# A change to a kernel

A Trainium2 kernel in Tile. Each change is traced through the code before it is run; then its result is given, and at the end why.

## The inputs

From the reference program:

~~~python
D_MODEL = 1024
BATCH = 1
SEQ = 512
DEPTH = 1
N_HEADS = 8
N_KV_HEADS = 2
HEAD_DIM = 64
GQA_GROUP = N_HEADS // N_KV_HEADS
ATTN_DIM = N_HEADS * HEAD_DIM
KV_DIM = N_KV_HEADS * HEAD_DIM
WINDOW = 128
ATTN_BLOCK = 128
ROT_DIM = HEAD_DIM // 4
ROPE_THETA = 500000.0
CONV_DIM = D_MODEL // 2
CONV_WIDTH = 3
SPLIT_SIZES = (ATTN_DIM, KV_DIM, KV_DIM, CONV_DIM, CONV_DIM, CONV_DIM, D_MODEL, D_MODEL)
PROJ_WIDTH = sum(SPLIT_SIZES)
SPLIT_POINTS = tuple(int(v) for v in np.cumsum(SPLIT_SIZES)[:-1])
N_GROUPS = 4
EXPERTS_PER_GROUP = 8
N_EXPERTS = N_GROUPS * EXPERTS_PER_GROUP
TOP_K = 2
D_FF_EXPERT = D_MODEL // 4
MOE_BLOCK = 128
NORM_EPS = 1e-6
MASK_VALUE = -1e30
DEPTH_2 = 2
GRID_W = 64
Q_BLOCK = 128
ROPE_THETA_2 = 10000.0
EPS = 1e-6
A_HEADS = 8
A_KV_HEADS = 2
B_HEADS = 8
B_Q_RANK = 384
B_KV_RANK = 256
B_NOPE = 64
B_ROPE = 32
B_V = 64
C_HEADS = 16
C_WIN_ROWS = 8
C_WIN_COLS = 16
D_FF = 4 * D_MODEL
A_Q = A_HEADS * HEAD_DIM
A_KV = A_KV_HEADS * HEAD_DIM
def setup_inputs(seed=0):
    out = dict(first_inputs(seed))
    for name, value in second_inputs(seed + 1).items():
        if name != "x":
            out[name + "_2"] = value
    return out
def setup_inputs(seed=0):
    import zlib
    import numpy as np
    out = dict(_drawn_inputs(seed))
    spreads = {}
    factors = {'q_norm_g': 7.567,
     'k_norm_g': 8.0,
     'attn_sink': 8.0,
     'b_router_group': 7.907,
     'b_router_expert': 5.142,
     'norm_mix_2': 4.155,
     'ev_a_q_norm_2': 8.0,
     'ev_a_k_norm_2': 8.0,
     'ev_b_q_norm_2': 8.0,
     'ev_b_kv_norm_2': 8.0,
     'od_rpb_2': 7.115}
    for name, (base, spread) in spreads.items():
        noise = np.random.default_rng([zlib.crc32(name.encode()), seed]).standard_normal(out[name].shape)
        drawn = base * np.exp(spread * noise) if base else spread * noise
        out[name] = __import__('jax').numpy.asarray(drawn.astype(out[name].dtype))
    for name, factor in factors.items():
        out[name] = (out[name] * factor).astype(out[name].dtype)
    return out
~~~

## The kernel

This version passes the check below. Parts that the changes do not touch are left out, as marked.

~~~python
from contextlib import ExitStack
import numpy as np
import concourse.bass as bass
import concourse.tile as tile
from concourse import mybir
F32 = mybir.dt.float32
F32R = mybir.dt.float32r
BF = mybir.dt.bfloat16
I32 = mybir.dt.int32
AF = mybir.ActivationFunctionType
OP = mybir.AluOpType
AX = mybir.AxisListType
T = 512
D = 1024
# ... lines 15 to 18 left out
NSPL = 4
SPL = 512
class Row:
    def __init__(self, tiles):
        self.tiles = tiles
        self.w = tiles[0].shape[1]
    def __getitem__(self, ix):
        a, b = ix[1].start, ix[1].stop
        return self.tiles[a // self.w][ix[0], a % self.w:b - a // self.w * self.w]
class Core:
    def __init__(self, ctx, tc, aps):
# ... lines 30 to 32 left out
        self.slab = ctx.enter_context(tc.tile_pool(name="slab", bufs=1))
        self.wp = ctx.enter_context(tc.tile_pool(name="wp", bufs=1))
        self.xs = ctx.enter_context(tc.tile_pool(name="xs", bufs=1, side="right"))
        self.wr = ctx.enter_context(tc.tile_pool(name="wr", bufs=1, side="right"))
        self.tmp = ctx.enter_context(tc.tile_pool(name="tmp", bufs=1, side="right"))
# ... lines 38 to 45 left out
        self.cur = 0
# ... lines 47 to 56 left out
    def add_job(self, ap, blocks, split=True, ring=0):
        j = len(self.jobs)
        self.jobs.append((ap, ring))
        gs, off = [], 0
        for w, n in blocks:
# ... lines 62 to 65 left out
            while n:
                k = min(n, SPL // w)
# ... lines 68 to 72 left out
    def _dma(self, most=None, queue=None):
        queue = queue or self.nc.sync
        while self.n_dma < (most or len(self.jobs)):
            ap, ring = self.jobs[self.n_dma]
            r = self.rings[ring]
# ... lines 78 to 81 left out
            if isinstance(t, Row):
# ... lines 83 to 93 left out
    def _split(self, upto):
        nc = self.nc
        while self.n_split < len(self.groups) and self.n_split <= upto:
            j, off, n, w, split, last = self.groups[self.n_split]
            if not split or j not in self.raw:
                break
            r = self.raw[j][:, off:off + n]
            if self.n_split in self.keep:
                h, l = self.keep[self.n_split]
            else:
                h = self.wp.tile([128, SPL], F32R, name="wh", tag="wh", bufs=NSPL)
                l = self.wp.tile([128, SPL], F32R, name="wl", tag="wl", bufs=NSPL)
            nc.scalar.copy(h[:, :n], r)
            self.spl[self.n_split] = (h, l)
            self.lows.append((self.n_split, l[:, :n], r, h[:, :n], j if last else None))
            self.n_split += 1
    def _lows(self, upto=None):
        while self.lows and (upto is None or self.lows[0][0] <= upto):
            _, l, r, h, j = self.lows.pop(0)
            self.nc.vector.tensor_sub(l, r, h)
            if j is not None:
                self._free(j)
    def blk_w(self, ahead=NSPL - 1):
        g = self.cur
        j, off, n, w, split, last = self.groups[g]
        self._lows()
        if self.blk_off == 0:
            self._split(g + ahead)
            self._lows(g)
# ... lines 123 to 125 left out
        if self.blk_off == n:
            del self.spl[g]
            self.cur += 1
            self.blk_off = 0
        return h[:, o:o + w], l[:, o:o + w]
    def take_raw(self):
        j = self.groups[self.cur][0]
        self.cur += 1
        self.n_split = self.cur
# ... lines 135 to 145 left out
    def pool(self, es, name, side="left"):
        return es.enter_context(self.tc.tile_pool(name=name, bufs=1, side=side, reuse_waits="tile"))
    def bank(self, tag="acc"):
        bufs = {"acc": 2, "S": 3, "T": 2, "O": 1}[tag]
        return self.ps.tile([128, 512], F32, name="ps" + tag, tag=tag, bufs=bufs)
    def t512(self, dt=F32, tag="t", bufs=7, pool=None):
        return (pool or self.tmp).tile([128, 512], dt, name=tag, tag=tag, bufs=bufs)
    def run(self, main):
        n = 0.0
        for _ in main:
# ... lines 156 to 176 left out
    def step(self):
        if self.side:
            try:
                next(self.side[0])
            except StopIteration:
                self.side.pop(0)
    def mm3(self, acc, wh, wl, xh, xl, first, last):
        nc = self.nc
        nc.tensor.matmul(acc, wh, xh, start=first, stop=False)
        nc.tensor.matmul(acc, wh, xl, start=False, stop=False)
        nc.tensor.matmul(acc, wl, xh, start=False, stop=last)
    def block(self, nk, xh, xl, acc, first=True, last=True, x0=0, ahead=NSPL - 1):
        for k in range(nk):
            wh, wl = self.blk_w(ahead)
            self.mm3(acc[:wh.shape[1]], wh, wl, xh[:, x0 + k], xl[:, x0 + k],
# ... lines 192 to 240 left out
    def few(self, shape, dt=F32):
        n = int(np.prod(shape))
        t = self.tmp.tile([128, 40], dt, name="few", tag="few", bufs=12)[:, :n]
# ... lines 244 to 251 left out
    def norm_tokens(self, s, n=D):
# ... lines 253 to 260 left out
        return self.rstd(t[:, :m], m, n)
    def rstd(self, t, m, n):
        a = self.few((m,))
        self.nc.vector.tensor_scalar(a, t, 1.0 / n, EPS, op0=OP.mult, op1=OP.add)
        r = self.tmp.tile([128, 4], F32, name="rcol", tag="rcol", bufs=3)[:, :m]
# ... lines 266 to 275 left out
    def row_tile(self, cols):
        out = self.tmp.tile([128, T], F32, name="rstd", tag="rstd", bufs=1)
# ... lines 278 to 281 left out
    def norm_begin(self, g0):
        H = self.slab.tile([128, NB, T], F32R, name="xh", tag="H")
        L = self.slab.tile([128, NB, T], F32R, name="xl", tag="L")
        s = self.tmp.tile([128, T], F32, name="ss", tag="ss", bufs=1)
# ... lines 286 to 289 left out
    def square(self, s, x, d, dve=False):
# ... lines 291 to 293 left out
        q = self.t512()[:, :x.shape[1]]
# ... lines 295 to 322 left out
def ffn(c, X, H, L, s, finish, halves=False):
    nc = c.nc
    c.mark("ffn")
    with c.tc.tile_pool(name="ffn", bufs=1, reuse_waits="tile") as pool:
        us = {}
        st = {}
        def evac(acc, uh, ul):
            r = c.t512()
            r2 = c.t512()
            u = c.t512()
# ... lines 333 to 356 left out
        def down(ch):
            uh, ul = us.pop(ch)
            for d in range(NB):
                acc = c.bank()
                yield from c.block(FC, uh, ul, acc)
                nc.vector.tensor_add(X[:, d], acc, X[:, d])
                if ch == 7:
                    finish(d)
        def down_halves():
            uh, ul = us.pop(7)
            ws = []
            for half in range(2):
                sl = slice(half * 256, half * 256 + 256)
                for d in range(NB):
                    acc = c.bank("S")[:, :256]
                    for f in range(FC):
                        if half == 0:
                            ws.append(c.blk_w())
                        c.mm3(acc, *ws[FC * d + f], uh[:, f, sl], ul[:, f, sl], f == 0, f == FC - 1)
# ... lines 376 to 378 left out
        def main():
            yield from up(0)
            for ch in range(8):
                if ch < 7:
                    yield from up(ch + 1)
                    yield from down(ch)
                elif halves:
                    yield from down_halves()
                else:
                    yield from down(7)
        if halves:
            keep = pool.tile([128, 2, 4, SPL], F32R, name="keep")
# ... lines 391 to 394 left out
def final(c, X, out):
# ... lines 396 to 399 left out
    def block(d, half):
        if not s:
            t = c.tmp.tile([128, T], F32, name="ss", tag="ss", bufs=1)
# ... lines 403 to 412 left out
    def scale(half, g):
        sl = slice(half * 256, half * 256 + 256)
        y = c.t512().rearrange("p (d t) -> p d t", t=256)
# ... lines 416 to 435 left out
def lay_ffn(up, down):
    u = blocks(up, 32, 8).transpose(2, 1, 0, 3).reshape(32, 128, 1024)
    dn = blocks(down, 8, 32)
    jobs = []
    order = []
    for ch in range(8):
        a = u[ch * 4:ch * 4 + 4].reshape(2, 2, 128, 1024).transpose(0, 2, 1, 3).reshape(2, 128, 2048)
        b = dn[ch * 4:ch * 4 + 4].transpose(2, 1, 0, 3).reshape(2, 4, 128, 512).transpose(0, 2, 1, 3).reshape(2, 128, 2048)
        order.append((a, b))
    jobs.append(order[0][0])
    for ch in range(8):
        if ch < 7:
            jobs.append(order[ch + 1][0])
        jobs.append(order[ch][1])
    return np.concatenate(jobs)
class Heads:
    def __init__(self, c, n, cos, sin, mask):
        self.c, self.n, self.cos, self.sin, self.mask = c, n, cos, sin, mask
        self.bank = c.bank("O")
    def take(self, acc, g, b, write):
        c, nc = self.c, self.c.nc
        z = c.t512(tag="z", bufs=4, pool=c.at)
        q = c.t512()
# ... lines 459 to 462 left out
        def turn():
            t1 = c.t512()
            t2 = c.t512()
# ... lines 466 to 499 left out
def v_tokens(c, acc, V, rcol):
    nc = c.nc
    vz = c.t512()
# ... lines 503 to 526 left out
def pairs_attn(c, units, scores, scale, pv, sink=None, lag=2, ready=None):
# ... lines 528 to 542 left out
    def t_step(u, hh, i):
# ... lines 544 to 546 left out
        p = d["p"].pop((hh, i))
        kbs = pv.kbs(i)
        t = c.bank("T")
        for m, kb in enumerate(kbs):
            o = pv.order(i, m) * 128
# ... lines 552 to 569 left out
    def f_step(u):
        d = st.pop(u)
        t = c.bank("T")
        c.pair_rows(d["rs"], t, pv.pieces)
        rb = c.t512()
# ... lines 575 to 585 left out
    while n < len(steps) or turns or ends or end:
# ... lines 587 to 595 left out
        if old:
            exps.pop(0)()
        c.scored = n == len(steps) and not exps
        if end is None and ends and c.now >= ends[0][0] + 3:
            end = f_step(ends.pop(0)[1])
# ... lines 601 to 608 left out
        if ripe and not (pv.busy and turns[0][1][1] == 1):
            x = turns.pop(0)[1]
# ... lines 611 to 615 left out
        elif not did:
# ... lines 617 to 634 left out
class WindowPV:
    def __init__(self, c, V, vcol, oh, ol, room):
        self.c, self.V, self.vcol, self.oh, self.ol, self.room = c, V, vcol, oh, ol, room
# ... lines 638 to 641 left out
    def order(self, i, m):
# ... lines 643 to 645 left out
    def alloc(self, u, hh):
        return self.room[(2 * u + hh) % 3]
# ... lines 648 to 661 left out
    def out(self, u, o, rb):
        t = self.c.t512()
# ... lines 664 to 681 left out
def window(c):
# ... lines 683 to 685 left out
    H = c.slab.tile([128, NB, T], F32R, name="xh", tag="H")
    L = c.slab.tile([128, NB, T], F32R, name="xl", tag="L")
# ... lines 688 to 693 left out
    for d in range(NB):
        g0 = GAINS["norm1"] + d
        c.split(xin[:, d], H[:, d], L[:, d], G[:, g0:g0 + 1])
        if d % 2 == 0:
            c._split(d // 2)
            c._lows()
    es1, es2, es3 = ExitStack(), ExitStack(), ExitStack()
    pool2 = c.pool(es1, "win2", "right")
    qst = pool2.tile([128, 4, 2, T], F32R, name="qst")
    oh, ol = qst[:, :, 0], qst[:, :, 1]
    chl = pool2.tile([128, 8, T], F32R, name="chl", tag="sga")
# ... lines 705 to 715 left out
    room = [pool.tile([128, 12, 128], F32, name="pt%d" % i) for i in range(3)]
    sq = pool.tile([128, 8], F32, name="sq")
    for i, r in enumerate(room):
# ... lines 719 to 742 left out
    def attn():
        yield from pairs_attn(c, range(4), scores, lambda u, hh, i: st["f"][:, i, 2 * u + hh:2 * u + hh + 1],
                              WindowPV(c, V, lambda u, hh: u // 2 * 64, oh, ol, room),
# ... lines 746 to 748 left out
    def evac(acc, out=None):
        z = c.t512(tag="z2", bufs=4, pool=pool2) if out is None else out
        nc.vector.tensor_mul(z, acc, st["rstd"])
        return z
    def conv(j, x, y):
        u = c.t512()
        cv = c.t512()
# ... lines 756 to 765 left out
    def gate(j, cv, z):
        co = c.t512()
# ... lines 768 to 770 left out
    def stats():
        s4 = c.few((4,))
        nc.vector.tensor_add(s4, sq[:, 0::2], sq[:, 1::2])
        st["rcol"] = c.rstd(s4, 4, D)
    def rows():
        st["rstd"] = c.row_tile(st["rcol"])
# ... lines 777 to 785 left out
    def main():
# ... lines 787 to 791 left out
        for m in range(6):
# ... lines 793 to 801 left out
            elif m == 5:
# ... lines 803 to 806 left out
        for j in range(4):
# ... lines 808 to 814 left out
            gate(j, cv, zs[2])
        z = c.t512()
# ... lines 817 to 827 left out
        for d in range(NB):
            acc = c.bank()
            yield from c.block(8, H, L, acc)
            if d == 0:
                st["sga"] = pool2.tile([128, 8, T], F32, name="sga", tag="sga")
# ... lines 833 to 845 left out
    def main2():
        for d in range(NB):
            acc = c.bank()
            yield from c.block(4, oh, ol, acc)
            t = c.t512()
            t2 = c.t512()
# ... lines 852 to 864 left out
def load_res(c, xr, res):
    for d, t in xr.items():
        c.nc.gpsimd.dma_start(t, res(d))
# ... lines 868 to 881 left out
        yield from c.block(7, mh, ml, accs[d], last=False)
# ... lines 883 to 885 left out
    X, xr = start()
    for acc in accs:
        yield from c.block(1, mh, ml, acc, first=False, x0=7)
# ... lines 889 to 915 left out
def l0(c, nn, accs, res, norm):
# ... lines 917 to 920 left out
    pool2 = c.pool(es, "ev2")
    qa = pool2.tile([128, 4, 2, T], F32R, name="qa")
    ob = pool2.tile([128, 4, 2, T], F32R, name="ob")
    es1 = ExitStack()
    pool = c.pool(es1, "ev")
    c.at, c.pbufs, c.pw = pool, 3, 512
# ... lines 927 to 929 left out
    room = [ptx[:, 0], ptx[:, 1], pool.tile([128, 4, T], F32, name="pt2")]
# ... lines 931 to 946 left out
    def scores_b(u, hh, i, nm, p):
# ... lines 948 to 951 left out
        qs = slice(i * 128, i * 128 + 128)
        for n, (x, y) in enumerate(((0, 0), (1, 0), (0, 1))):
            nc.tensor.matmul(t, q[:, hh, x, qs], k[:, h % 4, y], start=n == 0, stop=n == 2)
# ... lines 955 to 957 left out
    def latent(n, g0, tag, keep, after):
        ss = c.tmp.tile([128, T], F32, name="ss", tag="ss", bufs=1)
        for m in range(n):
            acc = c.bank()
            yield from c.block(8, H, L, acc)
            c.square(ss, acc, m)
            keep(m, acc, G[:, g0 + m:g0 + m + 1])
        def scale():
            t = c.bank("T")
            c.token_sums(ss, c.ones[:, 0:1], 1, t, 0)
# ... lines 968 to 978 left out
    def keep_kv(m, acc, g):
        zkv[m] = c.t512(tag="z", bufs=4, pool=pool)
# ... lines 981 to 996 left out
    def rows():
        st["rstd"] = c.row_tile(st["rcol"])
    def keep_k(r):
        st["k"] = r
    def scales():
# ... lines 1002 to 1006 left out
        heads.scale_k(st["k"], f[:, :, 0:2], kA, lambda: c.side.append(
            pairs_attn(c, range(4), scores_a, lambda u, hh, i: st["f"][:, i, 2 * u + hh:2 * u + hh + 1],
                       FullPV(c, VA, lambda u, hh: u // 2 * 64, qa[:, :, 0], qa[:, :, 1], room))))
    def main():
        c.ratio = 2.2
        for m in range(6):
# ... lines 1013 to 1022 left out
            elif m == 1:
# ... lines 1024 to 1034 left out
        nc.gpsimd.tensor_mul(csr, csr, st["rstd"])
        acc = c.bank()
        yield from c.block(8, H, L, acc)
        z = c.t512(tag="z", bufs=4, pool=pool)
        kb[0] = c.slab.tile([128, 4, 2, T], F32R, name="kb0", tag="H")
        kb[1] = c.slab.tile([128, 4, 2, T], F32R, name="kb1", tag="L")
        def rope_k(acc=acc, z=z):
            r, o = slice(64, 128), slice(0, 64)
            t = c.t512()
# ... lines 1044 to 1062 left out
        w = [c.blk_w(NSPL - 2), c.blk_w(NSPL - 2)]
        c.mark("l0 wait")
        def up(u, ahead):
            q = pool.tile([128, 2, 2, T], F32R, name="qb", tag="qb", bufs=2)
            for hh in range(2):
                acc = c.bank()
                yield from c.block(3, cq[:, 0], cq[:, 1], acc, ahead=ahead)
                z = c.t512(tag="z", bufs=4, pool=pool)
# ... lines 1071 to 1079 left out
        pv = FullPV(c, VB, lambda u, hh: (2 * u + hh) * 64, ob[:, :, 0], ob[:, :, 1], room)
# ... lines 1081 to 1083 left out
        for i in range(4):
            acc = c.bank()
            for k in range(2):
                x = [ckv[:, part, k, i * 128:i * 128 + 128] for part in range(2)]
                wh, wl = w[k]
                nc.tensor.matmul(acc, x[0], wh, start=k == 0, stop=False)
                nc.tensor.matmul(acc, x[0], wl, start=False, stop=False)
                nc.tensor.matmul(acc, x[1], wh, start=False, stop=k == 1)
# ... lines 1092 to 1096 left out
        for u in range(1, 4):
            while u >= 2 and c.started < u - 1:
                yield
            yield from up(u, NSPL - 1)
        yield from outproj(c, Cat(qa[:, :, 0], ob[:, :, 0]), Cat(qa[:, :, 1], ob[:, :, 1]),
                           lambda: 4 + pv.done, lambda: after_attn(c, es, es1, res), norm, nn)
# ... lines 1103 to 1106 left out
def after_attn(c, es, es1, res):
    xr = load_res(c, {d: c.t512() for d in range(2)}, res)
    es1.close()
    t = c.pool(es, "xr").tile([128, NB - 2, T], F32, name="xr")
    xr.update(load_res(c, {d: t[:, d - 2] for d in range(2, NB)}, res))
# ... lines 1112 to 1149 left out
class GridPV(WindowPV):
    def order(self, i, m):
# ... lines 1152 to 1167 left out
def l1(c, nn, res, norm):
# ... lines 1169 to 1172 left out
    pool2 = c.pool(es, "od2")
    oh = pool2.tile([128, 8, T], F32R, name="oh")
    ol = pool2.tile([128, 8, T], F32R, name="ol")
    es1 = ExitStack()
    pool = c.pool(es1, "od")
    c.at, c.pbufs, c.pw = pool, 4, 256
    st = {}
    room = [pool.tile([128, 14, 64], F32, name="pt%d" % i) for i in range(3)]
    qs = [pool.tile([128, 1216], F32R, name="q%d" % i) for i in range(3)]
    for x in qs:
# ... lines 1183 to 1186 left out
    V = c.xs.tile([128, 4, D], F32, name="V", tag="X")
# ... lines 1188 to 1223 left out
    def main():
        load_bias(0)
        bias(0)
        for half in range(2):
            accs = [c.bank(t) for t in (("S", "S", "S", "acc"), ("acc", "T", "T", "O"))[half]]
            for k in range(8):
                wh, wl = c.blk_w()
                for i in range(4):
                    x = [y[:, k, i * 128:i * 128 + 128] for y in (H, L)]
                    nc.tensor.matmul(accs[i], x[0], wh, start=k == 0, stop=False)
                    nc.tensor.matmul(accs[i], x[0], wl, start=False, stop=False)
                    nc.tensor.matmul(accs[i], x[1], wh, start=False, stop=k == 7)
                if half == 0 and k == 2:
                    st["rcol"] = c.norm_tokens(s)
                if half == 0 and k == 5:
                    st["rstd"] = c.row_tile(st["rcol"])
            for i in range(4):
                nc.scalar.activation(V[:, i, half * 512:half * 512 + 512], accs[i], AF.Copy,
                                     scale=st["rcol"][:, i:i + 1])
        pv = GridPV(c, V, lambda u, hh: (2 * u + hh) * 64, oh, ol, room)
        c.side.append(pairs_attn(c, range(8), scores, lambda u, hh, i: 1.0, pv, ready=lambda u: u in qk))
        c.mark("l1 pairs")
        for u in range(8):
            acc = c.bank()
            yield from c.block(8, H, L, acc)
            while c.started < u - 2:
                yield
            z = c.t512()
            nc.vector.scalar_tensor_tensor(z, acc, 0.125, st["rstd"], op0=OP.mult, op1=OP.mult)
            q = qs[u % 3]
            write_q(c, z, q[:, 64:].rearrange("p (h t) -> p h t", h=2)[:, :, :T], True)
            acc = c.bank()
            yield from c.block(8, H, L, acc)
            z = c.t512()
            nc.vector.tensor_mul(z, acc, st["rstd"])
            k = pool.tile([128, 2, 2, T], F32R, name="k", tag="k", bufs=3)
            write_k(c, z, k)
            c.later(9, lambda u=u, x=(q, k): qk.__setitem__(u, x))
        yield from outproj(c, oh, ol, lambda: pv.done, lambda: after_attn(c, es, es1, res), norm, nn)
    c.ratio = 1.7
    nn = {}
    c.run(main())
    es.close()
    return nn["x"], nn["n"][:3]
def lay_l1(i):
    o = {}
    w = i["od_w_qkv_2"][0]
    v = w[:, 2048:].reshape(2, 4, 128, 2, 512)
    o["od_v"] = v.transpose(3, 0, 2, 1, 4).reshape(4, 128, 2048)
    o["od_qk"] = mblocks(w, [x for p in range(8) for x in (p, 8 + p)], 2)
    o["od_out"] = lay_out(i["od_w_out_2"][0])
    r = np.zeros((4, 15, 4, 64), np.float32)
    r[:, :, :, 16:47] = i["od_rpb_2"][0].reshape(4, 4, 15, 31).transpose(0, 2, 1, 3)[:, ::-1, :, ::-1]
    o["rpb"] = r
    return o
def l1_constants():
    qc = np.repeat(np.arange(16), 8)[:, None]
    kc = np.arange(32)[None]
    return {"odmask": np.where((kc >= qc) & (kc < qc + 16), 0, NEG).astype(np.float32)}
NE = 32
# ... lines 1284 to 1290 stand in the diff
    order = moe_order()
    def piece(i, *ring):
        n = order[i]
        w = c.a["e_w"][n // 3]
        o = 2 * (n % 3)
        if len(ring) == 1:
            gs[n] = c.add_job(w[o:o + 2].rearrange("e p n -> p e n"), [(4096, 1)], split=False, ring=ring[0])
        else:
            gs[n] = sum((c.add_job(w[o + e], [(2048, 1)], split=False, ring=ring[e]) for e in range(2)), [])
    rooms = [(2,), (3,), (2,), (1,), (1,), (0, 0), (0, 4)]
    piece(0, 2)
    piece(4, 2)
    yield
    for i, ring in ((5, (1,)), (6, (1,)), (7, (0, 0)), (2, (6, 6)), (1, (5, 5)), (3, (3,)), (8, (0, 4))):
# ... lines 1305 to 1311 stand in the diff
    for n in order:
        c.groups += gs[n]
    yield
def moe_order():
    o = []
    for p in range(NP + 1):
        if p < NP:
            o += [3 * p, 3 * p + 1]
        if p:
            o.append(3 * p - 1)
    return o
class Moe:
    def __init__(self, c):
        self.es = ExitStack()
        self.c = c
        self.pool = pool = c.pool(self.es, "moe", "right")
        self.turns = 0
        self.xg = {}
        nc, a = c.nc, c.a
        self.rb = pool.tile([128, 36], F32, name="rb")
        self.mc = pool.tile([128, 664], F32, name="mc")
        self.wr = pool.tile([128, 8, 36], F32, name="wr")
        nc.sync.dma_start(self.wr, a["w_r"])
        nc.sync.dma_start(self.rb, a["rbias"])
        nc.sync.dma_start(self.mc, a["mcst"])
        c.rings[1] = [lambda: pool.tile([128, 4096], F32, name="ew", tag="ew", bufs=2), 2, 0]
        c._dma()
        self.wh = pool.tile([128, 8, 36], F32R, name="wrh")
        self.wl = pool.tile([128, 8, 36], F32R, name="wrl")
        self.iota = self.mc[:, 0:512]
        self.tri = pool.tile([128, 128], BF, name="tri")
        self.onesb = pool.tile([128, 128], BF, name="onesb")
        nc.gpsimd.tensor_copy(self.tri, self.mc[:, 512:640])
        nc.gpsimd.memset(self.onesb, 1.0)
        self.info = pool.tile([128, 4, NP, NI], BF, name="info")
        nc.gpsimd.memset(self.info[:, :, :, 11:12], 0.0)
        self.tok = pool.tile([128, 4, 2], BF, name="tok")
        nc.gpsimd.tensor_copy(self.tok, self.mc[:, 652:660].rearrange("p (b t) -> p b t", t=2))
        self.d4, self.d8 = self.mc[:, 640:644], self.mc[:, 644:652]
        self.hrows = c.dram.tile([T, D], F32, name="hrows")
    def norm(self):
        c, nc = self.c, self.c.nc
        s = [c.tmp.tile([128, T], F32, name="ss", tag="ss", bufs=1)]
        self.lacc = c.bank("O")
        c.split(self.wr, self.wh, self.wl)
        g0 = GAINS["norm2"]
        def done(d, xd):
            h, l = c.t512(F32R), c.t512(F32R)
            if d == NB - 1:
                c.square(s, xd, d)
            c.split(xd, h, l, c.gains[:, g0 + d:g0 + d + 1])
            if d < NB - 1:
                c.square(s, xd, d)
            else:
                self.rcol = c.norm_tokens(s)
            def pe():
                c.mm3(self.lacc[:36], self.wh[:, d], self.wl[:, d], h, l, d == 0, d == NB - 1)
                if d == NB - 1:
                    self.lg = c.t512()
                    nc.scalar.copy(self.lg[:36], self.lacc[:36])
# ... lines 1372 to 1375 left out
    def row(self, d, xd):
# ... lines 1377 to 1380 left out
        hr = c.t512()
# ... lines 1382 to 1386 left out
    def first(self, name, src, mx, desc, n):
        nc = self.c.nc
        v = self.small(name + "v", 4, n)
        nc.vector.tensor_tensor(v, src, mx[:, :, None].to_broadcast([128, 4, n]), op=OP.is_equal)
# ... lines 1391 to 1394 left out
        nc.vector.tensor_tensor(o, v, vm[:, :, None].to_broadcast([128, 4, n]), op=OP.is_equal)
        return o
    def route(self, X):
# ... lines 1398 to 1441 left out
        self.idc = self.small("idc", NP)
        self.idg = self.small("idg", NP, dt=I32)
        self.gate = self.small("gate", NP)
        self.rs = self.small("rs", NP)
        self.dest = self.small("dest", NP, dt=I32)
        self.eg, self.m1, self.m2, self.o1, self.o2, self.ogx, self.counts = eg, m1, m2, o1, o2, ogx, pt
    def gates(self):
# ... lines 1449 to 1481 left out
        r3 = self.small("r3", 4, 3, dt=BF)
        for i in range(3):
            nc.vector.tensor_copy(r3[:, :, i], rcol)
            if i < 2:
                nc.vector.tensor_sub(rcol, rcol, r3[:, :, i])
        nc.gpsimd.tensor_copy(self.info[:, :, :, 6:9], r3[:, :, None, :].to_broadcast([128, 4, NP, 3]))
        G3 = [self.info[:, :, :, i:6:3] for i in range(3)]
        Gp = Gf.rearrange("p b (n e) -> p b n e", e=2)
        nc.vector.tensor_copy(G3[0], Gp)
        nc.vector.tensor_sub(Gp, Gp, G3[0])
        nc.vector.tensor_copy(G3[1], Gp)
        nc.vector.tensor_sub(Gp, Gp, G3[1])
        nc.vector.tensor_copy(G3[2], Gp)
    def onehot(self, n, pos):
        oh = self.pool.tile([128, 4, 4, CAP], BF, name="oh", tag="oh", bufs=2)[:, :, :2 * n]
        self.c.nc.vector.tensor_tensor(oh, self.iota[:, None, None, :CAP].to_broadcast([128, 4, 2 * n, CAP]),
                                       pos[:, :, :, None].to_broadcast([128, 4, 2 * n, CAP]), op=OP.is_equal)
        return oh
    def slots(self, n, oh, idc, idg, full=False):
        c, nc = self.c, self.c.nc
        t = c.bank("T")
        self.pick(oh, t, 0, 2, [[self.tok[:, b]] * n for b in range(4)])
        si = self.pool.tile([128, 4, 2], F32, name="st", tag="st", bufs=2)[:, :n]
        nc.vector.tensor_copy(si, t[:, :2 * n].rearrange("p (a b) -> p a b", b=2))
        nc.vector.scalar_tensor_tensor(idc, si[:, :, 0], 4097.0, si[:, :, 1], op0=OP.add, op1=OP.add)
        nc.vector.tensor_scalar(idg, idc, -1.0, T - 1.0 if full else 8191.0, op0=OP.add, op1=OP.min)
    def pick(self, oh, t, o, w, cols):
        for pp in range(len(cols[0])):
            for b in range(4):
                self.c.nc.tensor.matmul(t[:, o + pp * w:o + pp * w + w],
                                        oh[:, b, 2 * pp:2 * pp + 2, :].rearrange("p e s -> p (e s)"), cols[b][pp],
                                        start=pp == 0 and b == 0, stop=b == 3, skip_group_check=True)
    def slots2(self, n, oh, info, gate, rs, idc=None, dest=None):
        c, nc = self.c, self.c.nc
        t = c.bank("T")
        self.pick(oh, t, 0, NI, [[info[:, b, pp] for pp in range(n)] for b in range(4)])
        si = self.pool.tile([128, 4, NI], F32, name="si", tag="si", bufs=2)[:, :n]
        nc.vector.tensor_copy(si, t[:, :NI * n].rearrange("p (a b) -> p a b", b=NI))
        nc.vector.tensor_reduce(gate[0:64], si[0:64, :, 0:3], axis=AX.X, op=OP.add)
        nc.vector.tensor_reduce(gate[64:128], si[64:128, :, 3:6], axis=AX.X, op=OP.add)
        nc.vector.tensor_reduce(rs, si[:, :, 6:9], axis=AX.X, op=OP.add)
        if dest is not None:
            for e, s in enumerate((slice(0, 64), slice(64, 128))):
                nc.vector.scalar_tensor_tensor(dest[s], si[s, :, 9 + e], 4095.0, idc[s], op0=OP.add, op1=OP.add)
    def gather(self, idg, p):
        if p < 2:
            self.xg[p] = self.pool2.tile([128, D], F32, name="xg%d" % p)
        xg = self.xg[p % 2]
        self.c.nc.gpsimd.indirect_dma_start(out=xg, out_offset=None, in_=self.hrows,
                                            in_offset=bass.IndirectOffsetOnAxis(ap=idg, axis=0),
                                            bounds_check=T - 1, oob_is_err=False)
        return xg
    def scatter(self, p, Y):
        self.c.nc.gpsimd.indirect_dma_start(out=self.c.yrows,
                                            out_offset=bass.IndirectOffsetOnAxis(ap=self.dest[:, p:p + 1], axis=0),
                                            in_=Y, in_offset=None, bounds_check=2 * T - 1, oob_is_err=False)
    def results(self, b, room):
        src = self.c.yrows.rearrange("(r b p) d -> b p r d", r=2, p=128)[b]
        o = 0
        for t in room.tiles:
# ... lines 1542 to 1554 stand in the diff
            x = X[:, 4 * h:4 * h + 4, b * 128:b * 128 + 128]
            nc.vector.tensor_add(x, t.rearrange("p (d t) -> p d t", t=128), x)
    def turn(self, xg):
        c, nc = self.c, self.c.nc
        xt = self.pool2.tile([128, 8, 128], F32, name="xt", tag="xt", bufs=2)
        for h in range(2):
            t = c.bank("T")
            for d in range(4):
                nc.tensor.transpose(t[:, d * 128:d * 128 + 128], xg[:, (4 * h + d) * 128:(4 * h + d) * 128 + 128], c.ident)
            g = c.gains[:, GAINS["norm2"] + 4 * h:GAINS["norm2"] + 4 * h + 4]
            nc.vector.tensor_mul(xt[:, 4 * h:4 * h + 4], t.rearrange("p (d s) -> p d s", s=128),
                                 g[:, :, None].to_broadcast([128, 4, 128]))
        return xt
    def gu(self, xt, w, rs):
        c, nc = self.c, self.c.nc
        acc = c.bank("S")
        for h in range(2):
            ws = w()
            for k in range(4):
                for e in range(2):
                    nc.tensor.matmul(acc[64 * e:64 * e + 64], xt[:, 4 * h + k, 64 * e:64 * e + 64],
                                     ws[e][:, k * 512:k * 512 + 512], start=h + k == 0, stop=h == 1 and k == 3,
                                     skip_group_check=True)
        sl = c.wp.tile([128, 256], F32, name="sl", tag="wl", bufs=NSPL)
        hd = c.wp.tile([128, 256], F32, name="hd", tag="wl", bufs=NSPL)
        nc.scalar.activation(sl, acc[:, :256], AF.Silu, scale=rs)
        nc.vector.scalar_tensor_tensor(hd, acc[:, 256:], rs, sl, op0=OP.mult, op1=OP.mult)
        return hd
    def turn_hid(self, hd):
        c, nc = self.c, self.c.nc
        t = c.bank("T")
        for f in range(2):
            nc.tensor.transpose(t[:, f * 128:f * 128 + 128], hd[:, f * 128:f * 128 + 128], c.ident)
        ht = c.wp.tile([128, 2, 128], F32, name="ht", tag="wl", bufs=NSPL)
        nc.scalar.copy(ht, t[:, :256].rearrange("p (f s) -> p f s", s=128))
        return ht
    def down(self, ht, ws, gate, Y):
        c, nc = self.c, self.c.nc
        for half in range(2):
            acc = c.bank("O" if half else "acc")
            for f in range(2):
                for e in range(2):
                    o = f * 1024 + half * 512
                    nc.tensor.matmul(acc[64 * e:64 * e + 64], ht[:, f, 64 * e:64 * e + 64], ws[e][:, o:o + 512],
                                     start=f == 0, stop=f == 1, skip_group_check=True)
            sl = slice(half * 512, half * 512 + 512)
            if len(Y) == 1:
                if half:
                    nc.vector.tensor_scalar(Y[0][:, sl], acc, gate, None, op0=OP.mult)
                else:
                    nc.scalar.activation(Y[0][:, sl], acc, AF.Copy, scale=gate)
                continue
# ... lines 1607 to 1615 stand in the diff
        acc = c.bank("S")
        n = 0
        for Y, C in slots:
            for y in Y:
                nc.tensor.matmul(acc, y[:, d * 128:d * 128 + 128], C, start=n == 0, stop=n == 2 * len(slots) - 1)
                n += 1
        nc.vector.tensor_add(X[:, d], acc, X[:, d])
    def beyond(self, X):
        c, nc, tc = self.c, self.c.nc, self.c.tc
        most = nc.values_load(self.most[0:1, 0:1], min_val=0, max_val=T, skip_runtime_bounds_check_because="a count of tokens")
        posd = c.dram.tile([NP, 128, 8], F32, name="posd")
        infod = c.dram.tile([NP, 128, 4 * NI], BF, name="infod")
        with tc.If(most > CAP):
            for b in range(4):
                nc.sync.dma_start(posd.rearrange("n p (b e) -> b p n e", e=2)[b],
                                  self.pos[:, b].rearrange("p (n e) -> p n e", e=2))
                nc.sync.dma_start(infod.rearrange("n p (b e) -> b p n e", e=NI)[b], self.info[:, b])
            with tc.For_i(0, NP, 1) as i:
                ps = self.pool.tile([128, 8], F32, name="bps")
                info = self.pool.tile([128, 4, 1, NI], BF, name="binfo")
                one = bass.ds(i, 1)
                nc.sync.dma_start(ps, posd[one].rearrange("o p n -> p (o n)"))
                nc.sync.dma_start(info.rearrange("p b o e -> p (b o e)"), infod[one].rearrange("o p n -> p (o n)"))
                for r in range(1, T // CAP):
                    nc.vector.tensor_scalar(ps, ps, -float(CAP), None, op0=OP.add)
                    idc = self.pool.tile([128, 1], F32, name="bidc")
                    idg = self.pool.tile([128, 1], I32, name="bidg")
                    gate = self.pool.tile([128, 1], F32, name="bgate")
                    rs = self.pool.tile([128, 1], F32, name="brs")
                    oh = self.onehot(1, ps.rearrange("p (b e) -> p b e", e=2))
                    self.slots(1, oh, idc, idg)
                    self.slots2(1, oh, info, gate, rs)
                    ew = c.a["e_w"]
                    turned = self.turn(self.gather(idg, 2))
                    def load(n):
                        W = c.rings[1][0]()
                        for e in range(2):
                            nc.sync.dma_start(W[:, 2048 * e:2048 * e + 2048], ew[one, 2 * n + e].rearrange("o p n -> p (o n)"))
                        return [W[:, :2048], W[:, 2048:]]
                    ws = [load(0), load(1)]
                    ht = self.turn_hid(self.gu(turned, lambda: ws.pop(0), rs))
                    wd = load(2)
                    Y = c.slab.tile([128, 2, D], F32R, name="by", tag="H")
                    self.down(ht, wd, gate, [Y[:, 0], Y[:, 1]])
                    C = c.slab.tile([128, T], F32R, name="bc", tag="L")
                    nc.vector.tensor_scalar(C, self.iota, idc, None, op0=OP.is_equal)
                    for d in range(NB):
                        self.comb(X, d, [([Y[:, 0], Y[:, 1]], C)])
    def early(self):
        return self.pool2.tile([128, 4096], F32, name="ey", tag="y0")
    def quarters(self):
        return Row([self.pool2.tile([128, D], F32, name="eq", tag="yq", bufs=4) for _ in range(2)])
def moe(c, X, nn, next_g):
    nc = c.nc
    c.mark("moe")
    m = c.moe
    m.pool2 = c.pool(m.es, "moe2")
    c.rings[3] = [m.early, 1, 0]
    c.rings[6] = [m.quarters, 2, 0]
    c._dma()
    m.route(X)
    ohs = {}
    def onehot(p, n=2):
        ohs[p] = n, m.onehot(n, m.pos[:, :, 2 * p:2 * p + 2 * n])
    def slots(p):
        n, oh = ohs[p]
        m.slots(n, oh, m.idc[:, p:p + n], m.idg[:, p:p + n], p < 2)
    def slots2(p):
        n, oh = ohs.pop(p)
        m.slots2(n, oh, m.info[:, :, p:p + n], m.gate[:, p:p + n], m.rs[:, p:p + n], m.idc[:, p:p + n], m.dest[:, p:p + n])
    gather = lambda p: m.gather(m.idg[:, p:p + 1], p)
    xg = {}
    for p in range(2):
        onehot(p, 1)
        slots(p)
        xg[p] = gather(p)
    m.gates()
    c.rings[4] = [lambda: Row([c.t512() for _ in range(4)]), 1, 0]
    turns = iter(("wh", "wl"))
    def halves():
        tag = next(turns)
        return Row([c.wp.tile([128, SPL], F32, name="we", tag=tag, bufs=NSPL) for _ in range(4)])
    c.rings[5] = [halves, 2, 0]
    c._dma(queue=nc.scalar)
    xt = {0: m.turn(xg.pop(0))}
    slots2(0)
    slots2(1)
    C = {}
    Y = {}
    held = []
    def w():
        release()
        j, r = c.take_raw()
        held.append(j)
        if len(c.jobs[j][0].shape) == 3:
            return [r[:, :2048], r[:, 2048:]]
        j, r2 = c.take_raw()
        held.append(j)
        return [r, r2]
# ... lines 1715 to 1721 stand in the diff
    for p in range(NP + 1):
        if p < NP:
            hd = m.gu(xt.pop(p), w, m.rs[:, p:p + 1])
            release()
        if p == 0:
            slots(2)
            slots2(2)
        if p + 2 < NP:
            xg[p + 2] = gather(p + 2)
        if p + 1 < NP and p < 1:
# ... lines 1732 to 1770 stand in the diff
        if p < 6:
            onehot(2 * p + 4)
    m.beyond(X)
    c.mark("lastcomb")
    nn = c.norm_begin(next_g)
    accs = [c.bank(), c.bank()]
    c._split(c.cur + 1)
# ... lines 1778 to 1784 stand in the diff
        if d >= 2:
            for acc in accs:
                for _ in c.block(1, *nn[:2], acc, first=d == 2, last=d == NB + 1, x0=d - 2):
                    pass
    m.es.close()
    return nn[:3], accs
def lay_moe(i):
    o = {}
    wr = np.concatenate([i["w_router_group"][0], i["w_router_expert"][0]], axis=1)
    o["w_r"] = wr.reshape(8, 128, 36).transpose(1, 0, 2)
    o["rbias"] = np.broadcast_to(np.concatenate([i["b_router_group"][0], i["b_router_expert"][0]]), (128, 36))
    gu = np.concatenate([i["w_gate_e"][0], i["w_up_e"][0]], axis=2)
    gu = gu.reshape(NP, 2, 2, 4, 128, 512).transpose(0, 2, 1, 4, 3, 5).reshape(NP, 4, 128, 2048)
    dn = i["w_down_e"][0].reshape(NP, 2, 2, 128, 1024).transpose(0, 1, 3, 2, 4).reshape(NP, 2, 128, 2048)
    o["e_w"] = np.concatenate([gu, dn], axis=1)
    return o
def moe_constants():
    m = np.zeros((128, 664), np.float32)
    p = np.arange(128)
    m[:, :512] = 1 + np.arange(512)
    m[:, 512:640] = p[:, None] < p[None]
    m[:, 640:644] = [4, 3, 2, 1]
    m[:, 644:652] = [8, 7, 6, 5, 4, 3, 2, 1]
    for b in range(4):
        m[:, 652 + 2 * b] = p
        m[:, 653 + 2 * b] = 128 * b - 4096
    return {"mcst": m}
def feat3(w):
    return np.concatenate([feat(r) for r in w], axis=1)
def perm(x):
    return x.reshape(x.shape[:-1] + (8, 64)).swapaxes(-1, -2).reshape(x.shape)
def mblocks(w, order, per):
    kb = w.shape[0] // 128
    b = w.reshape(kb, 128, -1, 128).transpose(2, 1, 0, 3)[order]
    n = len(order) // per
    return b.reshape(n, per, 128, kb * 128).transpose(0, 2, 1, 3).reshape(n, 128, per * kb * 128)
def lay_out(w, early=4):
    b = w.reshape(8, 128, 8, 128).transpose(2, 0, 1, 3)
    order = [(d, k) for k in range(7) for d in range(2)] + [(d, k) for d in range(2, early) for k in range(7)]
    order += [(d, 7) for d in range(early)] + [(d, k) for d in range(early, 8) for k in range(8)]
    return np.stack([b[d, k] for d, k in order]).reshape(4, 16, 128, 128).transpose(0, 2, 1, 3).reshape(4, 128, 2048)
def alternate(o):
    o[0] = o[0].reshape(128, 2, 8, 128).transpose(0, 2, 1, 3).reshape(128, -1)
    return o
def lay_window(i):
    w = i["w_in"][0]
    o = {}
    o["w_in_a"] = alternate(mblocks(w, [4, 0, 1, 2, 3, 5, 10, 14, 6, 11, 15, 7, 12, 16, 8, 13, 17, 9], 2))
    o["w_gccp"] = np.concatenate([mblocks(w, list(range(26, 34)), 1),
                                  mblocks(i["w_conv_proj"][0], list(range(8)), 1)], axis=2)
    o["w_in_g"] = mblocks(w, list(range(18, 26)), 2)
    o["w_ap"] = mblocks(i["w_attn_proj"][0], list(range(8)), 4)
    o["w_out"] = lay_out(i["w_out"][0], 2)
    xT = i["x"][0].T.reshape(8, 128, 512).transpose(1, 0, 2)
    o["xT"] = xT
    o["xN"] = i["x"][0].reshape(4, 128, 1024).transpose(1, 0, 2).reshape(128, 4096)
    o["xP"] = perm(xT)
    return o
def lay_gains(i):
    two = lambda v: np.concatenate([v, v])[:, None]
# ... lines 1845 to 1855 left out
def constants():
# ... lines 1857 to 1864 left out
    wc, ws = np.ones((64, T), np.float32), np.zeros((64, T), np.float32)
    wc[:16], ws[:16] = c, s
    o["wcos"], o["wsin"] = np.tile(wc, (2, 1)), np.tile(ws, (2, 1))
# ... lines 1868 to 1882 left out
def body(ctx, tc, a):
# ... lines 1884 to 1894 left out
    c.yrows = c.dram.tile([2 * T, D], F32, name="yrows")
    c.xdr = c.dram.tile([128, NB, T], F32, name="xdr")
    c.xdr2 = c.dram.tile([128, NB, T], F32, name="xdr2")
    X, nn = window(c)
    nn, accs = moe(c, X, nn, GAINS["mix0"])
    X, nn = l0(c, nn, accs, lambda d: c.xdr[:, d], lambda: c.norm_begin(GAINS["ffn0"]))
# ... lines 1901 to 1907 left out
    X, nn = l1(c, box["n"][:3], lambda d: c.xdr2[:, d], lambda: c.norm_begin(GAINS["ffn1"]))
    ffn(c, X, *nn, final(c, X, a["out"]), halves=True)
def kernel(**inputs):
# ... lines 1911 to 1919 left out
    o = r.results[0]["out"].transpose(1, 0, 2).reshape(D, 64, 8)
    return np.ascontiguousarray(o.transpose(2, 1, 0).reshape(1, T, D))
~~~

## The check

Each version is built for the chip and then run in the instruction-level simulator with its race detector on. The run must end, and the outputs must be finite and agree with the reference within bounds. A version can fail by a data race, a semaphore race, a deadlock, NaN or inf, wrong values, a read of memory that it has not written, or a refusal by the build. The simulator fills memory that was never written with NaN and refuses most reads of bytes that still belong to an earlier tile. Tile gives a tile its slot at its first write; tiles of one tag take their slots in the order in which the code first writes them, while other ready work may be reordered; a deadlock over slots is found when the kernel is built.

## Change 1, to the kernel above

~~~diff
--- before.py
+++ after.py
@@ -1284,7 +1284,7 @@
 NP = 16
 CAP = 64
 NI = 12
-NS = 12
+NS = 14
 DROWS = 4
 def moe_jobs(c):
     gs = {}
@@ -1305,7 +1305,7 @@
         piece(i, *ring)
     for i in range(9, len(order)):
         ring = rooms.pop(0)
-        if ring == (3,) and i > order.index(3 * NS + 3):
+        if ring == (3,) and i > order.index(3 * NS - 1):
             ring = rooms.pop(0)
         rooms.append(ring)
         piece(i, *ring)
@@ -1542,13 +1542,14 @@
             self.c.nc.gpsimd.dma_start(t, src[:, o // D, o % D:o % D + room.w])
             o += room.w
         return room
+    def sum_results(self, room):
+        for h in range(2):
+            r = room[:, h * 512:h * 512 + 512]
+            self.c.nc.gpsimd.tensor_add(r, r, room[:, D + h * 512:D + h * 512 + 512])
     def add_results(self, X, b, room):
         c, nc = self.c, self.c.nc
         for h in range(2):
-            r = room[:, h * 512:h * 512 + 512]
-            nc.vector.tensor_add(r, r, room[:, D + h * 512:D + h * 512 + 512])
-        for h in range(2):
-            t = c.bank("T")
+            t = c.bank("TS"[b % 2])
             for d in range(4):
                 o = h * 512 + d * 128
                 nc.tensor.transpose(t[:, d * 128:d * 128 + 128], room[:, o:o + 128], c.ident)
@@ -1607,9 +1608,8 @@
             nc.scalar.activation(Y[0][:, sl], acc, AF.Copy, scale=gate)
             nc.vector.scalar_tensor_tensor(Y[1][:, sl], acc, gate, Y[0][:, sl], op0=OP.mult, op1=OP.subtract)
     def spread(self, p):
-        c = self.c
-        C = c.t512(F32R) if p >= NP - 2 else c.tmp.tile([128, T], F32R, name="C", tag=("rstd", "ss")[p % 2], bufs=1)
-        c.nc.vector.tensor_scalar(C, self.iota, self.idc[:, p:p + 1], None, op0=OP.is_equal)
+        C = self.c.t512(F32R)
+        self.c.nc.vector.tensor_scalar(C, self.iota, self.idc[:, p:p + 1], None, op0=OP.is_equal)
         return C
     def comb(self, X, d, slots):
         c, nc = self.c, self.c.nc
@@ -1715,7 +1715,7 @@
     def release():
         while held:
             c._free(held.pop(0))
-    comb = lambda qs, d: m.comb(X, d, [(Y[q], C[q]) for q in qs])
+    comb = lambda q, d: m.comb(X, d, [(Y[q], C[q])])
     c.mark("experts")
     onehot(2)
     ht = {}
@@ -1732,39 +1732,38 @@
             xt[p + 1] = m.turn(xg.pop(p + 1))
         o = p - 1
         if o == NP - 1:
-            for i in range(2):
-                m.add_results(X, 2 + i, res[i])
-        if o >= NP - 2:
+            for i in range(4):
+                m.add_results(X, i, res[i])
             for d in range(NB):
-                comb((o - 1,) if o == NP - 1 else (o - 2, o - 1), d)
+                comb(o - 1, d)
         if o >= 0:
             tile = lambda dt: m.pool2.tile([128, D], dt, name="y", tag="yq", bufs=4)
-            if o == NS:
-                y = m.pool2.tile([128, 4, D], F32R, name="y4", tag="y0")
             if o < NS:
                 Y[o] = (tile(F32),)
-            elif o < NP - 2:
-                Y[o] = (y[:, 2 * (o - NS)], y[:, 2 * (o - NS) + 1])
             else:
                 Y[o] = (tile(F32R), tile(F32R))
-            m.down(ht.pop(o), w(), m.gate[:, o:o + 1], Y[o])
+            ws = w()
+            if o == NP - 1:
+                c._split(c.cur + 1)
+                c._lows()
+            m.down(ht.pop(o), ws, m.gate[:, o:o + 1], Y[o])
             release()
             if o < NS:
                 m.scatter(o, Y[o][0])
+            else:
+                C[o] = m.spread(o)
             if o == NS - 1:
-                rooms = (lambda: Row([c.wp.tile([128, SPL], F32, name="yr", tag="wh", bufs=NSPL) for _ in range(4)]),
-                         lambda: Row([tile(F32), tile(F32)]))
-                res = [m.results(i, rooms[i]()) for i in range(2)]
-            if o >= NS:
-                C[o] = m.spread(o)
+                y = m.pool2.tile([128, 4, D], F32, name="y4", tag="y0")
+                res = [Row([c.wp.tile([128, SPL], F32, name="yr", tag="wh", bufs=NSPL) for _ in range(4)]),
+                       Row([tile(F32), tile(F32)]), Row([y[:, 0], y[:, 1]]), Row([y[:, 2], y[:, 3]])]
+                for i in range(4):
+                    m.results(i, res[i])
+                for r in res:
+                    m.sum_results(r)
         if 1 <= p < NP - 1:
             xt[p + 1] = m.turn(xg.pop(p + 1))
         if p < NP:
             ht[p] = m.turn_hid(hd)
-        if o == NP - 3:
-            for i in range(2):
-                m.add_results(X, i, res[i])
-            res = [m.results(2 + i, rooms[i]()) for i in range(2)]
         if 1 <= p < 7:
             slots(2 * p + 2)
             slots2(2 * p + 2)
@@ -1778,7 +1777,7 @@
     c._lows()
     for d in range(NB + 2):
         if d < NB:
-            comb((NP - 1,), d)
+            comb(NP - 1, d)
         if 1 <= d <= NB:
             nn[3](d - 1, X[:, d - 1])
             nc.sync.dma_start(c.xdr[:, d - 1], X[:, d - 1])
~~~

### Trace

1. The hunks in order.
 - `NS` goes from 12 to 14, so pairs 0..13 scatter to `yrows` and pairs 14 and 15 combine by matmul.
 - In `moe_jobs` the ring 3 cutoff becomes `order.index(3 * NS - 1)`.
 - `sum_results` is new and adds the two halves of a row on GpSimd. `add_results` loses its vector add and takes bank "T" or "S".
 - `spread` always uses a `t512`.
 - The `comb` lambda takes a single pair.
 - The expert loop reads all four result blocks at o = 13, into four "wh" tiles, two "yq" tiles and the "y0" tile. It adds them at o = 15 and splits early at o = 15.
 - The last comb takes `comb(NP - 1, d)`.

2. Ring cutoff. `order` is 0, 1, then 3p, 3p+1, 3p-1 at indices 3p-1, 3p, 3p+1. The old cutoff, job 39, stands at index 38. The new one, job 41, stands at 43. The rooms rotate with period 7 from i = 9, so (3,) falls at 10, 17, 24, 31, 38, 45. Under both cutoffs 38 is kept and 45 is dropped, so the ring plan is unchanged. The tail is 43 (0,4), 44 (2,), 45 (2,), 46 (1,), 47 (1,).

3. Tag "y0", one slot. Is the `early` tile finished before `y4`? Its last piece is index 38, job 39, the first half of the gate/up weights of pair 13. `gu` reads it at p = 13, and the second `w()` begins with `release()`. `y4` is first written at p = 14, and no later ring 3 piece exists. The size is 4*1024*4 = 16384 bytes, the same as [128, 4096] F32. The order holds.

4. Tag "yq", four slots. From o = 10 the sequence is Y10, Y11, Y12, Y13, r1a, r1b, Y14a, Y14b, Y15a, Y15b.
 - r1a and r1b need two slots out of Y10..Y12, whose scatters stand earlier.
 - Y14a and Y14b need the slots of Y12 and Y13, also already scattered.
 - At p = 16, `add_results(X, 1, res[1])` and `comb(14, d)` stand before `Y[15]` is created. They free both r1 and Y14.
 No tile waits on a later reader.

5. Tag "wh", four slots. `res[0]` takes all four at p = 14. Between there and p = 16, `gu` and `turn_hid` use only "wl". The next "wh" writer is `c._split(c.cur + 1)` at o = 15, placed after `add_results(X, 0, res[0])` in the same pass.

6. Early split and tag "wl". `w()` has taken job 47, so `cur` and `n_split` point at the first following group, and upto = cur+1 gives at most two groups. If a raw job is absent, `if not split or j not in self.raw: break` leaves the work to the later `_split`. The "wl" sequence is ht14, sl15, hd15, ht15, l0, l1. ht14 was read by `down(14)` and sl15 by the multiply, so l0 and l1 have slots while ht15 stays for `down(15)`. If `_lows` frees a following job, that touches its own ring, while the held job 47 is in ring 1. `release()` still follows `down`.

7. `beyond` now runs with two "wl" tiles live across the `If` and the loop. Is that a deadlock? Two slots remain. sl and hd take them. sl is last read by the write of hd. ht then takes sl's slot while hd is read by the transposes. The next round's sl takes hd's slot, free since those transposes. Two are enough, since slots come from a free pool. "ew" already serves three loads from two slots in the same body. The two low tiles were written before the `If` and are read after it. "wh" is not touched there.

8. `results` and `sum_results`.
 - `Row.w` is 512 for the "wh" tiles, giving four DMAs at o = 0, 512, 1024, 1536.
 - It is 1024 for the others: `y[:, 0]` has shape [128, 1024].
 - For h = 1 and w = 1024, `room[:, 512:1024]` gives tile 0, 512:1024, and `room[:, 1536:2048]` gives tile 1, 512:1024. For w = 512 these are tiles 1 and 3.
 Every added byte was loaded.

9. GpSimd legality and ordering. The adds use F32 SBUF operands only, and the Trainium skill (GPSIMD Engine Reference) bars GpSimd from PSUM. The loads come from DRAM tile `yrows` after scatter 13; Tile orders them through its tracked accesses, and the add waits for the DMA by semaphore. The skill's warning about one Q7 core reading partitions another wrote does not bite, because the elementwise add stays in each core's partitions. The gathers end at p = 13, so a blocked Pool queue holds no weight or gather that the scatters need.

10. Are rows of `yrows` defined when a token's expert is in pair 14 or 15? Nothing scatters them, so they rest on an initial fill. The old version had the same kind of hole for pairs 12..15. The fill is in left-out lines. `dest` is built from `info` column 9+e plus 4095 plus `idc`, where an empty slot's `idc` is 4097. That is 8192, beyond `bounds_check=2 * T - 1`, if its info column is 0. No printed arithmetic there names NS.

11. Contributions. Pairs 0..13 scatter once, before the only reads at o = 13. Pair 14 combines at o = 15, pair 15 in the last loop. For o = 14 and 15, `Y[o]` is a pair of F32R tiles and `down` takes its split branch. `comb` issues two matmuls with stop at n = 1. No pair is missed or doubled.

12. Tag "t", seven slots. Ring 4's row of four is last used at index 43, job 41, the down weights of pair 13. It is released at o = 13, before C14 is written. C14 and C15 came from `t512` before too. The "rstd" and "ss" tiles stay for their other users, and no pool grows.

13. PSUM. `add_results` alternates T, S, T, S for b = 0..3. T has two buffers and S three. Each fills a bank with four transposes and is read by a vector add. A live tile owns its bank, so the following `comb` in S waits for the reader. Dropping the vector add leaves the transposes dependent on the GpSimd add, a cross-engine dependency that Tile signals.

14. Weighing. No slot cycle, unwritten read or lost contribution appears. The riskiest new access is the pair of low tiles held in "wl" through `beyond`; it closes because `scalar_tensor_tensor(hd, ...)` ends sl before ht is needed. A smaller doubt is the unseen fill of `yrows` and any unseen use of NS. The forecast is that the version passes.

Verdict before the run: it passes the check (chance of passing: 80 in 100).

### Result

The version deadlocked.

~~~text
DeadlockException: Deadlock detected!
Tile sl_4620 (needed by I-4530, BassTileConditionalBlock from kernel.py::1628) is waiting for a slot of tag 'wl' of pool 'wp' (bufs=4); only 2 of that tag's slots are held (by wl_4498, wl_4501), but this control-flow block can't start until as many are free as its body uses.
If the tiles on a line above must be live at the same time, raise bufs= for their tag or give some of them another tag.
  line 1916, in kernel: with tile.TileContext(nc) as tc, ExitStack() as ctx:
~~~

## Trying a fix

The block opened in `beyond`, I-4530, cannot start: tag "wl" has four slots, and wl_4498 and wl_4501 hold two. These are the lows of the two groups taken by the new `c._split(c.cur + 1)` at o = 15. The new `c._lows()` writes them before `m.beyond(X)`, and their readers stand in the `c.block` calls after it. Two slots stay free, while the body writes `sl`, `hd` and `ht`. Step 7 let these share two slots in turn, but the block reserves its whole need on entry. Before the change, all low writes there followed the block. A repair can delay the first low write past `beyond`; slots are given at the write, so `_split` may stay. The `c._lows()` after it already writes what is pending. The highs use "wh", which the body never uses.

~~~diff
--- before.py
+++ after.py
@@ -1746,5 +1746,4 @@
             if o == NP - 1:
                 c._split(c.cur + 1)
-                c._lows()
             m.down(ht.pop(o), ws, m.gate[:, o:o + 1], Y[o])
             release()
~~~

Only the highs are copied before the block, so all four "wl" slots can be free when it starts, and the pending lows are written just after it, before `blk_w` uses them. The raw tiles stay held across `beyond`, as they did in the passing version. The remaining risks are the two "wh" tiles live through the block and a second fault in the new result reads that the build had not reached. Both look small; a pass is expected. Chance of passing: 86 in 100.

The patched version passed the check.

The run confirms that delaying the first low writes past `beyond` clears the deadlock; the patched version was not run on a chip. The patch cures the fault for the check and gives up only the early `_lows`. In the printed code only the lows that `_split` makes bear the name `wl`, so `wl_4498` and `wl_4501` are two such tiles. Another tag for those lows would also serve, if space allows.

## Why change 1 failed

The rule comes from the message: a control-flow block starts only when as many slots of a tag are free as its body uses. The message does not print that number, but two free slots were too few, so it is at least three, although reuse inside the body could manage with two. Before the change the split and its lows stood after `m.beyond(X)`, so no low tile was held when the block had to start. With the lows ahead of it, their readers stood behind the waiting block, and that circle could not open.

On a chip. The build stops while the instructions are being ordered, so no program exists and nothing reaches a chip.

The trace in hindsight. Step 7 went wrong. It picked the right place and closed it with "Two are enough, since slots come from a free pool." It counted how few slots straight-line code could manage with. That reuse was assumed to be available to a conditional block without a check on how the block gets its slots. Tile schedules everything inside an `If` as one unit, and by the message this block can't start until as many slots of the tag are free as its body uses.

The printed code gave the numbers: three "wl" names in `gu` and `turn_hid`, `bufs=NSPL` with `NSPL = 4`, and two low tiles whose readers follow `m.beyond(X)`. The body writes those three tiles in each of the seven rounds of `range(1, T // CAP)`, and only two slots were left for them. The code alone does not show whether the block asks for three slots or all four.

Step 14 repeated the error by calling the same access closed. Step 6 was right that the slots suffice up to `down(15)`, but stopped short of the block. The recounts of step 2 and step 4 hold. The patched version keeps the early split and its "wh" copies, so the position of the low writes decided the case.

To carry over. When a change writes a tile earlier so that it lives across a Tile `If` block, and the block's body uses no tile of its tag that was written before the block, subtract the held slots of its tag from `bufs` and compare the rest with the number of slots of that tag that the block's body uses, which must all be free at entry. Do not compare it with the fewest slots that reuse inside the body could manage with. A slot is held from the tile's first write, so look at where that write stands.
